# A change to a kernel

A Trainium2 kernel in raw Bass. Each change is traced through the code before it is run; then its result is given, and at the end why.

## The inputs

From the reference program:

~~~python
D_MODEL = 1024
BATCH = 1
SEQ = 2048
DEPTH = 1
MEM_LEN = 256
SB_HEADS = 4
SB_HEAD_DIM = 128
SB_WIDTH = SB_HEADS * SB_HEAD_DIM
Q_BLOCK = 128
POOL_WINDOWS = (2, 4, 8, 16)
POOL_GROUPS = 4
POOL_GROUP_DIM = 128
POOL_WIDTH = POOL_GROUPS * POOL_GROUP_DIM
LRU_BLOCKS = 8
LRU_BLOCK_DIM = 64
LRU_WIDTH = LRU_BLOCKS * LRU_BLOCK_DIM
CONV_WIDTH = 4
LRU_C = 8.0
XA_HEADS = 4
XA_HEAD_DIM = 128
XA_WIDTH = XA_HEADS * XA_HEAD_DIM
N_BRANCH = 4
BRANCH_WIDTH = 512
DN_ALPHA = (2 * DEPTH) ** 0.25
DN_BETA = (8 * DEPTH) ** -0.25
LN_EPS = 1e-5
SPLIT_SIZES = (SB_WIDTH, SB_WIDTH, SB_WIDTH, SB_WIDTH, POOL_WIDTH, POOL_WIDTH, LRU_WIDTH, LRU_WIDTH, XA_WIDTH, XA_WIDTH, N_BRANCH * D_MODEL)
IN_WIDTH = 10 * 512 + N_BRANCH * D_MODEL
kernel_name = 'hybrid_stickbreak_pool_rglru_memxattn'
_drawn_inputs = setup_inputs
def setup_inputs(seed: int = 0) -> dict:
    key = jax.random.key(seed)
    ks = jax.random.split(key, 20)
    f32 = jnp.float32
    nrm = lambda k, shape, fan_in, mult=1.0: jax.random.normal(k, shape, f32) * (fan_in ** -0.5) * mult
    x = jax.random.normal(ks[0], (BATCH, SEQ, D_MODEL), f32)
    mem = jax.random.normal(ks[1], (BATCH, MEM_LEN, D_MODEL), f32)
    w_in = nrm(ks[2], (DEPTH, D_MODEL, IN_WIDTH), D_MODEL)
    w_pool = nrm(ks[3], (DEPTH, POOL_GROUPS, POOL_GROUP_DIM, POOL_GROUP_DIM), POOL_GROUP_DIM)
    pool_scale = 1.0 + 0.02 * jax.random.normal(ks[4], (DEPTH, POOL_WIDTH), f32)
    conv_w = nrm(ks[5], (DEPTH, CONV_WIDTH, LRU_WIDTH), CONV_WIDTH)
    conv_b = 0.01 * jax.random.normal(ks[6], (DEPTH, LRU_WIDTH), f32)
    w_rg = nrm(ks[7], (DEPTH, LRU_BLOCKS, LRU_BLOCK_DIM, LRU_BLOCK_DIM), LRU_BLOCK_DIM)
    b_rg = 0.01 * jax.random.normal(ks[8], (DEPTH, LRU_WIDTH), f32)
    w_ig = nrm(ks[9], (DEPTH, LRU_BLOCKS, LRU_BLOCK_DIM, LRU_BLOCK_DIM), LRU_BLOCK_DIM)
    b_ig = 0.01 * jax.random.normal(ks[10], (DEPTH, LRU_WIDTH), f32)
    a_c = jax.random.uniform(ks[11], (DEPTH, LRU_WIDTH), f32, minval=0.9, maxval=0.999)
    sig = a_c ** (1.0 / LRU_C)
    lru_L = jnp.log(sig) - jnp.log1p(-sig)
    w_mem_kv = nrm(ks[12], (DEPTH, D_MODEL, 2 * XA_WIDTH), D_MODEL)
    w_branch = nrm(ks[13], (DEPTH, N_BRANCH, BRANCH_WIDTH, D_MODEL), BRANCH_WIDTH, DN_BETA)
    w_out = nrm(ks[14], (DEPTH, D_MODEL, D_MODEL), D_MODEL, DN_BETA)
    ln_g = 1.0 + 0.02 * jax.random.normal(ks[15], (DEPTH, D_MODEL), f32)
    ln_b = 0.02 * jax.random.normal(ks[16], (DEPTH, D_MODEL), f32)
    return {'x': x, 'mem': mem, 'w_in': w_in, 'w_pool': w_pool, 'pool_scale': pool_scale,
            'conv_w': conv_w, 'conv_b': conv_b, 'w_rg': w_rg, 'b_rg': b_rg, 'w_ig': w_ig, 'b_ig': b_ig,
            'lru_L': lru_L, 'w_mem_kv': w_mem_kv, 'w_branch': w_branch, 'w_out': w_out,
            'ln_g': ln_g, 'ln_b': ln_b}
def setup_inputs(seed=0):
    import zlib
    import numpy as np
    out = dict(_drawn_inputs(seed))
    spreads = {}
    factors = {'mem': 6.048,
     'pool_scale': 200.0,
     'conv_b': 200.0,
     'b_rg': 200.0,
     'b_ig': 200.0,
     'w_mem_kv': 5.701,
     'ln_g': 23.431,
     'ln_b': 23.421,
     'conv_w': 25.984,
     'w_rg': 64.0,
     'w_ig': 37.592,
     'lru_L': 44.536}
    for name, (base, spread) in spreads.items():
        noise = np.random.default_rng([zlib.crc32(name.encode()), seed]).standard_normal(out[name].shape)
        drawn = base * np.exp(spread * noise) if base else spread * noise
        out[name] = __import__('jax').numpy.asarray(drawn.astype(out[name].dtype))
    for name, factor in factors.items():
        out[name] = (out[name] * factor).astype(out[name].dtype)
    return out
~~~

## The kernel

This version passes the check below. Parts that the changes do not touch are left out, as marked.

~~~python
from contextlib import ExitStack
import concourse.bass as bass
from concourse import mybir
F32 = mybir.dt.float32
F32R = mybir.dt.float32r
ALU = mybir.AluOpType
ACT = mybir.ActivationFunctionType
AX_X = mybir.AxisListType.X
P = 128
SEQ = 2048
D = 1024
MEM = 256
HALVES = 2
T = SEQ // HALVES
C = 512
# ... lines 16 to 43 left out
PIECES = 14
PRODUCTS = 7
B11, T1, B21, T2, B22, T3, T4 = range(0, 14, 2)
NU = 14
PLAIN = {B11: (0, 0), B11 + 1: (2, 0), B21: (4, 0), B21 + 1: (6, 0), B22: (4, 1), B22 + 1: (6, 1)}
PLACE = (0, 1, 2, 3, 8, 9, 4, 5, 6, 7, 10, 11, 12, 13)
SUM_ORDER = ((T1, T1 + 1, T3, T3 + 1, T2, T2 + 1, T4, T4 + 1), (T3, T3 + 1, T1, T1 + 1, T2, T2 + 1, T4, T4 + 1))
HI_ORDER = ((0, 1, 2, 3, 4, 5, 10, 11, 6, 7, 8, 9, 12, 13), (4, 5, 0, 1, 10, 11, 2, 3, 6, 7, 8, 9, 12, 13))
LO_ORDER = ((0, 1, 2, 3, 4, 5, 6, 7, 8, 9, 10, 11, 12, 13), (4, 5, 0, 1, 2, 3, 6, 7, 8, 9, 10, 11, 12, 13))
BLOCKS = C // P
HALF = C // 2
KEPT = 4
LAST = 768
TURN, TAIL = 3, 5
LEAD = ((4, 4, 4, 4), (4, 2, 2, 2))
AHEAD, BESIDE = 6, 3
PROMPT = (4, 5, 8, 9)
def wait_if(engine, semaphore, count):
    if count > 0:
        engine.wait_ge(semaphore, count)
def steps_of(half):
    out = []
    for c in range(NC):
        own = half * NC + c
        for k in range(own, -1, -1):
            for j in range(BLOCKS):
                out.append((c, k, j, C - P * (j + 1) if k == own else 0, k == own, k == 0))
    return out
STEPS = [steps_of(h) for h in range(HALVES)]
NS = [len(s) for s in STEPS]
ENDS = [[max(i for i, step in enumerate(s) if step[0] == c) for c in range(NC)] for s in STEPS]
ND = NC * BLOCKS
def first_step(half, h):
    return half * HEADS * NS[0] + h * NS[half]
def first_group(half, h):
    return first_step(half, h) // BLOCKS
def diagonals(half, h, s):
    return (half * HEADS + h) * ND + sum(step[4] for step in STEPS[half][:s + 1])
def filling(half, h):
    g0 = half * PAIRS
    if h + 1 < HEADS:
        return [(g, i) for g in (g0 + 2 * h + 2, g0 + 2 * h + 3) for i in range(PIECES)]
    return [(g0 + M0, i) for i in range(PIECES)] + [(g0 + M0 + 1, i) for i in range(AHEAD)]
def beside(half, h):
    return [(g, i) for g, i in filling(half, h) if g % PAIRS != M0 + 1 or i < BESIDE]
def with_values(s):
    return s >= TAIL + 2 and s % BLOCKS in (0, BLOCKS - 1)
def share_of(half, s):
    return 1 + (s % BLOCKS == 0) if with_values(s) else 6 if half and s >= NS[half] else 4 if half else 2
def halves_filled(half, h, s):
    n = 2 * len(filling(half, h))
    whole = sum(share_of(half, t) for t in range(NS[half] + TAIL))
    part = sum(share_of(half, t) for t in range(min(s + 1, NS[half] + TAIL)))
    made = 2 * LEAD[half][h] + (n - 2 * LEAD[half][h]) * part // whole
    return made if half else made // 2 * 2
def filled(half, h, s):
    return halves_filled(half, h, s) // 2
def stage_of(g):
    l = g % PAIRS
    for name, first, n in (("head", 0, 0), ("merge", M0, 0), ("pool", POOL0, 1), ("merge", M1, 1), ("lru", LRU0, 2),
                           ("merge", M2, 2), ("xa", XA0, 3), ("merge", M3, 3)):
        if l >= first:
            found = name, n, l - first
    return found
def build(nc, xt, xrow, memt, w8, w4, wgate, wpool, prm, cst, ln_g, ln_b, out):
    with ExitStack() as ctx:
        base = (nc.sbuf_base + 31) // 32 * 32
        KIB = 1024
        def at(name, kib, shape, dt=F32):
            return nc.alloc_sbuf_tensor_at(name, [P] + shape, dt, offset=base + int(kib * KIB))
        def sem(name):
            return ctx.enter_context(nc.semaphore(name))
        XBH = [at(f"XBH{b}", 8 * PLACE[b], [2, C], F32R) for b in range(NU)]
        XBL = [at(f"XBL{b}", 8 * PLACE[b] + 4, [2, C], F32R) for b in range(NU)]
        XBS = {b: at(f"XBS{b}", 8 * PLACE[b] + 4, [2, C]) for b in range(NU) if b not in PLAIN}
        RAW = [at(f"RAW{p}", 112 + 4 * p, [KD, P]) for p in range(2)]
        WH1, WHS, WH2 = at("WH1", 120, [KD, P], F32R), at("WHS", 124, [2 * KD, P], F32R), at("WH2", 132, [4, P], F32R)
        WL1, WLS, WL2 = at("WL1", 134, [KD, P], F32R), at("WLS", 138, [2 * KD, P], F32R), at("WL2", 146, [4, P], F32R)
        SR = at("SR", 138, [2 * KD, P])
        R = 148
# ... lines 124 to 130 stand in the diff
        IDENT = at("IDENT", RC + 1, [P])
        NEVER = at("NEVER", RC + 1.5, [P])
        COUNT = at("COUNT", RC + 2, [len(WINDOWS), HALO])
        PRM = at("PRM", RC + 2.25, [KB, P_ALL])
        HSTATE = at("HSTATE", RC + 2.40625, [KB])
        LHALO = at("LHALO", RC + 2.46875, [KB, 4])
        PHALO = at("PHALO", RC + 2.53125, [KB, HALO])
        SM = at("SM", RC + 2.78125, [32])
        SM2 = at("SM2", RC + 2.90625, [64])
        STATS = at("STATS", RC + 3.15625, [TB, 12])
        ST = [at(f"ST{i}", R + 4 * i, [T]) for i in range(3)]
        STL = [at(f"STL{i}", R + 4 * i, [T], F32R) for i in range(3)]
        KHT = [at(f"KHT{i}", R + 12 + 4 * i, [T], F32R) for i in range(2)]
        QH = at("QH", R + 20, [T], F32R)
        QL = at("QL", R + 24, [T], F32R)
        QR = at("QR", R + 24, [T])
        SHARE = [at(f"SHARE{i}", R + 28 + 2 * i, [C]) for i in range(2)]
        REST = at("REST", R + 32, [BLOCKS, C + 2])
# ... lines 149 to 156 stand in the diff
        PS = [at(f"PS{i}", R + 32 + 4.0625 * i, [HALO + T]) for i in range(2)]
        PLH = at("PLH", R + 40.125, [T], F32R)
        PLL = at("PLL", R + 44.125, [T], F32R)
        PU = at("PU", R + 48.25, [HALO + T])
        PG = [at(f"PG{i}", R + 52.3125 + 4 * i, [T]) for i in range(2)]
        WPR = at("WPR", R, [HEADS, P])
# ... lines 163 to 174 stand in the diff
        PTH = [at(f"PTH{c}", R + k, [MEM // P, C], F32R) for c, k in enumerate((44, 60.25))]
        PTL = [at(f"PTL{c}", R + k, [MEM // P, C], F32R) for c, k in enumerate((0, 64.25))]
        XQL = at("XQL", R + 48, [T], F32R)
        XQR = at("XQR", R + 48, [T])
        AG = [at(f"AG{i}", R + 52 + 4 * i, [T]) for i in range(2)]
        KM = [at(f"KM{i}", R + 68.25 + i, [MEM], F32R) for i in range(2)]
        VM = [at(f"VM{i}", R + k, [MEM // P, P], F32R) for i, k in enumerate((70.25, 28))]
        WO = [[at(f"WO{i}H", 32 * i, [KD, C], F32R), at(f"WO{i}L", 32 * i + 16, [KD, C], F32R)] for i in range(2)]
        MERGED = at("MERGED", 64, [FT, T])
        MH = [at(f"MH{i}", 96 + 4 * i, [KD, P], F32R) for i in range(2)]
        ML = [at(f"ML{i}", 104 + 4 * i, [KD, P], F32R) for i in range(2)]
        LNG = at("LNG", R + 28, [D])
        LNB = at("LNB", R + 16, [D])
        RES = [at(f"RES{i}", R + k, [D]) for i, k in enumerate((20, 64.25, 24))]
        OR = [at(f"OR{i}", k, [KD, P]) for i, k in enumerate((112, 116, 120, 134, 124, 138, 128, 142))]
        XBE = {b: at(f"XBE{b}", R + k, [2, C]) for b, k in ((T3, 0), (T3 + 1, 12), (T1, 4), (T1 + 1, 8))}
        XRAW = [at(f"XRAW{j}", R + 32 + 8 * j, [2, T]) for j in range(KD // 2)]
        CRAW = at("CRAW", 96, [C_ALL])
        MW = at("MW", 32, [MEM_TILES, KD, P])
        MRAW = at("MRAW", R + 8, [KD, MEM])
        KMA = [at(f"KMA{i}", R + 24 + 4 * i, [HEADS, MEM], F32R) for i in range(2)]
        VMA = [at(f"VMA{i}", R + k, [HEADS, MEM // P, P], F32R) for i, k in enumerate((16, 64.25))]
        pk_q = nc.dram_tensor("pk_q", (HALVES, HEADS, P, T), F32).ap()
        pk_k = nc.dram_tensor("pk_k", (HEADS, P, SEQ // C, 2, C), F32).ap()
        pk_v = nc.dram_tensor("pk_v", (HEADS, P, SEQ // P, 2, P), F32).ap()
        pk_y = nc.dram_tensor("pk_y", (2, P, T), F32).ap()
        pk_m = nc.dram_tensor("pk_m", (FT, P, T), F32).ap()
        km_keep = nc.dram_tensor("km_keep", (2, P, HEADS * MEM), F32).ap()
        vm_keep = nc.dram_tensor("vm_keep", (2, P, HEADS * MEM), F32).ap()
        def bank(name, n=1):
            return ctx.enter_context(nc.psum_tensor(name, [P, n * C], F32))
        J = [bank(f"J{i}") for i in range(3)]
        ZZ, JX, AO = bank("ZZ", 2), bank("JX"), bank("AO", 2)
        Z0, Z1, ACC, OB = ZZ[:, 0:C], ZZ[:, C:2 * C], AO[:, 0:C], AO[:, C:2 * C]
        ZB, TB_ = [Z0, Z1], [JX, ACC]
        BR = [[Z0, Z1], [ACC, OB]]
        KBANK = [ACC, OB, JX, J[2]]
        ROWS = J + [JX, Z0, Z1, ACC, OB]
        w_raw, w_hi, s_raw = [sem(f"w_raw{i}") for i in range(2)], sem("w_hi"), sem("s_raw")
        a_lo, s_lo, t_lo = sem("a_lo"), sem("s_lo"), sem("t_lo")
        pr_done, cp_done, ad_done = sem("pr_done"), sem("cp_done"), sem("ad_done")
        x_in, t_raw, x_hi, x_lo = [sem(f"x_in{i}") for i in range(KD // 2)], sem("t_raw"), sem("x_hi"), sem("x_lo")
        big_raw = [sem(f"big_raw{k}") for k in range(FT)]
        c_in, c_made, exp_l, small = sem("c_in"), sem("c_made"), sem("exp_l"), sem("small")
        m_in = [sem(f"m_in{i}") for i in range(2)]
        mk_hi, mk_kept = sem("mk_hi"), sem("mk_kept")
        mk_done, mk_free, mv_done, mv_free = sem("mk_done"), sem("mk_free"), sem("mv_done"), sem("mv_free")
        q_kept, k_kept, y_kept = sem("q_kept"), sem("k_kept"), sem("y_kept")
        v_kept = [sem("v_hi_kept"), sem("v_lo_kept")]
        k_hi, k_lo, q_in, q_hi, q_lo = sem("k_hi"), sem("k_lo"), sem("q_in"), sem("q_hi"), sem("q_lo")
        k_in, v_in = [sem(f"k_in{i}") for i in range(2)], sem("v_in")
        y_back = sem("y_back")
        v_tr, v_hi, v_blk = sem("v_tr"), sem("v_hi"), sem("v_blk")
        z_done, z_masked, share_done = sem("z_done"), sem("z_masked"), sem("share_done")
        scan_done, w_done, ones_made = sem("scan_done"), sem("w_done"), sem("ones_made")
        wt_done, wt_hi, wt_lo, pv_done = sem("wt_done"), sem("wt_hi"), sem("wt_lo"), sem("pv_done")
        sig, sil, y_f, y_hi, y_lo = sem("sig"), sem("sil"), sem("y_f"), sem("y_hi"), sem("y_lo")
        b_raw, b_hi, b_lo = [sem(f"b_raw{i}") for i in range(2)], sem("b_hi"), sem("b_lo")
        branch_done, gate_sig, mu_done, merged = sem("branch_done"), sem("gate_sig"), sem("mu_done"), sem("merged")
        m_kept, mb_in, m_back = [sem(f"m_kept{i}") for i in range(2)], [sem(f"mb_in{i}") for i in range(2)], sem("m_back")
        pw_in, pw_hi, pw_lo = sem("pw_in"), sem("pw_hi"), sem("pw_lo")
        pl_f, pl_hi, pl_lo, mix_done = sem("pl_f"), sem("pl_hi"), sem("pl_lo"), sem("mix_done")
        gw_in, xc_act, xc_f = sem("gw_in"), sem("xc_act"), sem("xc_f")
        gates_done, l_sig, l_act = sem("gates_done"), sem("l_sig"), sem("l_act")
        r_in, i_in, l_in = sem("r_in"), sem("i_in"), sem("l_in")
        l_var, l_root, l_scan = sem("l_var"), sem("l_root"), sem("l_scan")
        km_back, vm_back, xq_hi, xq_lo = sem("km_back"), sem("vm_back"), sem("xq_hi"), sem("xq_lo")
        sc_done, pt_hi, mx_done, ex_done = sem("sc_done"), sem("pt_hi"), sem("mx_done"), sem("ex_done")
        nm_done, tr_done, pt_done, xo_done = sem("nm_done"), sem("tr_done"), sem("pt_done"), sem("xo_done")
        wo_hi = sem("wo_hi")
        wo_dve, wo_pool = sem("wo_dve"), sem("wo_pool")
        mt_hi, mt_lod, mt_lop = sem("mt_hi"), sem("mt_lod"), sem("mt_lop")
        row_done, row_free, stat_done = sem("row_done"), sem("row_free"), sem("stat_done")
        xr_in, ln_in, var_done, std_done = [sem(f"xr_in{i}") for i in range(3)], sem("ln_in"), sem("var_done"), sem("std_done")
        inv_done, scaled, o_ready, o_rest = sem("inv_done"), sem("scaled"), sem("o_ready"), sem("o_rest")
        o_out = [sem(f"o_out{i}") for i in range(3)]
        LN = [SM2[:, 32 + 8 * i:40 + 8 * i] for i in range(2)]
        L_MEAN, L_VAR, L_STD, L_INV = 0, 1, 2, 3
        GLAST = HALVES * PAIRS - 1
        S_END = [first_step(half, HEADS) for half in range(HALVES)]
# ... lines 255 to 279 left out
        def dest(g):
# ... lines 281 to 288 left out
            if kind == "lru":
                return LU_[i % 2][:, 4:], LG[i % 2][:]
# ... lines 291 to 293 left out
        def _(sp):
# ... lines 295 to 313 left out
            def keep_keys(g):
                half, h = g // PAIRS, g % PAIRS // 2
                hh = half * HEADS + h
                for part, of in enumerate((KHT[h % 2], places(half, STL)[1])):
# ... lines 318 to 327 left out
            def load_k(half, h, i):
                n, k = first_group(half, h) + i, STEPS[half][BLOCKS * i][1]
                if i == 0:
                    sp.wait_ge(k_kept, 32 * (half * HEADS + h + 1))
                wait_if(sp, z_done, BLOCKS * (n - 1))
                sp.dma_start(KC[n % 2][:].bitcast(F32), pk_k[h, :, k ^ 1]).then_inc(k_in[n % 2], 16)
            def load_v(half, h, i):
                n, k = first_group(half, h) + i, STEPS[half][BLOCKS * i][1]
# ... lines 336 to 339 left out
                sp.dma_start(VC[:].bitcast(F32), pk_v[h, :, BLOCKS * (k ^ 1):BLOCKS * (k ^ 1) + BLOCKS]).then_inc(v_in, 16)
# ... lines 341 to 358 left out
            def attention(half, h):
# ... lines 360 to 362 left out
                for s in range(ns + TAIL + 1):
# ... lines 364 to 374 left out
                    elif BLOCKS < s <= ns and s % BLOCKS == 0:
                        load_v(half, h, s // BLOCKS - 1)
                    if BLOCKS <= s and s % BLOCKS == 0 and s + BLOCKS < ns:
                        load_k(half, h, s // BLOCKS + 1)
# ... lines 379 to 409 left out
            def order_gates(half, h):
# ... lines 411 to 420 left out
                for dst, src in ((LR[h][lower], first[lower]), (LR[h][upper], second[upper])):
# ... lines 422 to 522 left out
            for half in range(HALVES):
# ... lines 524 to 539 left out
                for n, first in enumerate((POOL0, LRU0, XA0)):
# ... lines 541 to 578 left out
        def _(pe):
# ... lines 580 to 665 left out
            def scores(half, h, s):
                gs = first_step(half, h) + s
                c, k, j, a, diag, end = STEPS[half][s]
                n = gs // BLOCKS
# ... lines 670 to 690 left out
            def values(half, h, i):
# ... lines 692 to 697 left out
                blocks = j + 2 if diag else BLOCKS
                for b in range(blocks):
                    q = P if diag and b == j + 1 else 0
                    mm = pass3(OB[:, j * P + q:j * P + HALF], (VC[:, BLOCKS - 1 - b, 0, :], VC[:, BLOCKS - 1 - b, 1, :]),
                               (WTH[:, gp % 2, b, q:HALF], WTL[:, gp % 2, b, q:HALF]), diag and j == 0 and b == 0)
                mm.then_inc(pv_done, 1)
            def attention(half, h):
# ... lines 705 to 707 left out
                for s in range(ns + TAIL + 1):
                    if s < ns:
                        scores(half, h, s)
                    first = with_values(s) and s < ns + TAIL and s % BLOCKS != 0
                    if first:
                        values(half, h, 2 * ((s - TAIL - 2) // BLOCKS))
                    for k in range(halves_filled(half, h, s - 1), halves_filled(half, h, s)):
                        piece(*fill[k // 2], (k % 2,))
                    if with_values(s) and s < ns + TAIL and not first:
                        values(half, h, 2 * ((s - TAIL - 2) // BLOCKS) + 1)
                    if 0 <= s - TURN < ns:
                        turned(half, h, s - TURN)
            def branch(half, n, i):
                for p in range(2):
# ... lines 722 to 724 left out
                    for k in range(KB):
                        if f == 0:
                            pe.wait_ge(y_lo, (half * NB + n) * KB + k + 1)
                        for m, (w, y) in enumerate(((BH, YH), (BH, YL), (BL, YH))):
# ... lines 729 to 850 left out
        def _(act):
# ... lines 852 to 1041 left out
            def turned_hi(half, h, s):
                gs = first_step(half, h) + s
                c, k, j, a, diag, end = STEPS[half][s]
                n = j + 1 if diag else BLOCKS
# ... lines 1046 to 1171 left out
            def gate_values(half, h):
# ... lines 1173 to 1177 left out
                for b, (dst, made) in enumerate(((Y[HEADS - 1], ZZ), (XC[(h + 1) % 2], AO))):
# ... lines 1179 to 1183 left out
            def decays(half, h):
# ... lines 1185 to 1187 left out
                silu_of(half, 2, h, half * PAIRS + LRU0 + h, LG[h % 2][:])
                r, nsp, once = LR[h][:], PRM[:, h, P_NSPH:P_NSPH + 1], PRM[:, h, P_NSP:P_NSP + 1]
# ... lines 1190 to 1194 left out
                nc.scalar.activation(LA[:], r, ACT.Exp, scale=nsp, bias=nsp).then_inc(l_act, 1)
                act.wait_ge(l_act, 3 * hh + 2)
                nc.scalar.activation(r, r, ACT.Exp, scale=once, bias=once).then_inc(l_act, 1)
            def root(half, h):
                table(SET_SQRT)
                act.wait_ge(l_var, half * HEADS + h + 1)
                r = LR[h][:]
# ... lines 1202 to 1317 left out
        def _(dve):
# ... lines 1319 to 1485 left out
            def remainder(half, h, s):
# ... lines 1487 to 1489 left out
                n, before = C - a, C - STEPS[half][s - BLOCKS][3]
                if h == 0 and s < 2:
                    dve.wait_ge(ones_made, half + 1)
                wait_if(dve, wt_done, gs - BLOCKS + 1)
# ... lines 1494 to 1496 left out
            def turned_lo(half, h, s):
                gs = first_step(half, h) + s
                c, k, j, a, diag, end = STEPS[half][s]
                n, p, q = j + 1 if diag else BLOCKS, gs // 2 % 2, slice(j % 2 * P, (j % 2 + 1) * P)
                dve.wait_ge(wt_hi, gs + 1)
                wait_if(dve, pv_done, gs // 2 - 1)
                V_.tensor_tensor(WTL[:, p, 0:n, q], TB_[gs % 2][:, 0:n * P].rearrange("p (b q) -> p b q", q=P),
                                 WTH[:, p, 0:n, q].bitcast(F32), ALU.subtract).then_inc(wt_lo, 1)
            def output(half, h, c):
                dve.wait_ge(pv_done, 2 * (first_group(half, h) + (ENDS[half][c] + 1) // BLOCKS))
# ... lines 1507 to 1642 left out
            def variance(half, h):
                hh = half * HEADS + h
                dve.wait_ge(l_act, 3 * hh + 3)
                r = LR[h][:]
# ... lines 1647 to 1652 left out
            def recur(half, h):
# ... lines 1654 to 1656 left out
                r = LR[h][:]
                link(V_.scalar_tensor_tensor(r, r, 0.5 * ROOT_DOWN, LI[h][:], ALU.mult, ALU.mult))
                link(V_.tensor_copy(SM2[:, 0:1], HSTATE[:, h:h + 1]))
                link(V_.tensor_tensor_scan(LT[:], LA[:], r, SM2[:, 0:1], ALU.mult, ALU.add))
                V_.tensor_copy(HSTATE[:, h:h + 1], LT[:, T - 1:T]).then_inc(l_scan, 1)
                dve.wait_ge(l_scan, hh + 1)
            def recurred(half, h):
                dve.wait_ge(sil, (half * NB + 2) * KB + h + 1)
                for c in range(NC):
                    s = slice(c * C, (c + 1) * C)
                    V_.tensor_tensor(Y[h][:, s], LT[:, s], Y[h][:, s], ALU.mult).then_inc(y_f, 1)
# ... lines 1668 to 1737 left out
            for half in range(HALVES):
# ... lines 1739 to 1779 left out
                for h in range(HEADS):
                    hooks = {11: lambda: convolve(half, h)}
                    if h:
                        hooks[13] = lambda: (variance(half, h - 1), rest_of_second(g0 + LRU0 + h + 1),
                                             silu(half, 2, h - 1, LG[(h - 1) % 2][:]),
# ... lines 1785 to 1789 left out
                merge(half, 2, {1: lambda: recur(half, HEADS - 2), 5: lambda: recurred(half, HEADS - 2),
                                11: lambda: (variance(half, HEADS - 1),
                                             silu(half, 2, HEADS - 1, LG[(HEADS - 1) % 2][:])),
# ... lines 1793 to 1988 left out
def kernel(**inputs):
# ... lines 1990 to 1995 left out
    order = [j * HEADS + h for h in range(HEADS) for j in range(4)]
# ... lines 1997 to 2007 left out
    for r, name in enumerate(("w_rg", "w_ig")):
# ... lines 2009 to 2021 left out
    for g, w in enumerate(WINDOWS):
# ... lines 2023 to 2033 left out
~~~

## The check

Each version is built for the chip and then run in the instruction-level simulator with its race detector on. The run must end, and the outputs must be finite and agree with the reference within bounds. A version can fail by a data race, a semaphore race, a deadlock, NaN or inf, wrong values, a read of memory that it has not written, or a refusal by the build. The simulator fills memory that was never written with NaN and refuses most reads of bytes that still belong to an earlier tile. The race detector takes semaphore waits and drains, with what follows from them, as order. Queue order serves between TensorE's matmuls and transposes, except in the row-tile case below; on another engine it does not order a compute instruction's write after an earlier compute instruction's read, whatever the distance. It also counts as data races, when nothing orders them, two engines on one PSUM bank and 32-partition quadrant, reads included; two matmuls from different row tiles of one tiling mode into one bank and quadrant; and two Pool instructions in which different Q7 cores both read or both write the same 16 partitions, the cores being counted from each operand's start partition. A wait on an engine's compute instruction covers its earlier compute instructions. Most reads of SBUF or PSUM bytes last written under another tensor's name are refused, padding included.

## Change 1, to the kernel above

~~~diff
--- before.py
+++ after.py
@@ -124,7 +124,7 @@
         RC = R + 71.25
         Y = [at(f"Y{h}", R + k, [T]) for h, k in enumerate((20, 24, 12, 16))]
         YL = [at(f"YL{h}", R + k, [T], F32R) for h, k in enumerate((20, 24, 12, 16))]
-        B = R + 48.03125
+        B = R + 48.125
         BRAW = [at(f"BRAW{i}", B + 2 * i, [KB, P]) for i in range(2)]
         BH = [at(f"BH{i}", B + 4 + 2 * i, [KB, P], F32R) for i in range(2)]
         BL = [at(f"BL{i}", B + 8 + 2 * i, [KB, P], F32R) for i in range(2)]
@@ -149,8 +149,8 @@
         WTH = at("WTH", R + 40.03125, [2, BLOCKS, HALF], F32R)
         KC = [at(f"KC{i}", R + 48.03125 + 4 * i, [2, C], F32R) for i in range(2)]
         KEEP = at("KEEP", R + 56.03125, [2, C + 2])
-        WTL = at("WTL", R + 60.0625, [2, BLOCKS, HALF], F32R)
-        VC = at("VC", R + 68.0625, [BLOCKS, 2, P], F32R)
+        WTL = at("WTL", R + 60.125, [2, BLOCKS, HALF], F32R)
+        VC = at("VC", R + 68.125, [BLOCKS, 2, P], F32R)
         GT = [ST[1], ST[2], ST[0], at("GT3", R + 28, [T])]
         YH = [at(f"YH{h}", R + k, [T], F32R) for h, k in enumerate((40, 32, 36, 44))]
         MB = [at(f"MB{i}", R + 60.25 + 4 * i, [T]) for i in range(2)]
@@ -163,12 +163,12 @@
         WPH = at("WPH", R + 2, [HEADS, P], F32R)
         WPL = at("WPL", R + 28, [HEADS, P], F32R)
         LI_ = [at(f"LI{i}", R + k, [T]) for i, k in enumerate((0, 4, 44.03125))]
-        LR_ = [at(f"LR{i}", R + k, [T]) for i, k in enumerate((28, 8, 52.0625))]
+        LR_ = [at(f"LR{i}", R + k, [T]) for i, k in enumerate((28, 8, 52.125))]
         LI, LR = [LI_[i] for i in (0, 1, 0, 2)], [LR_[i] for i in (0, 1, 0, 2)]
         XC = [at(f"XC{i}", R + 32 + 4 * i, [T]) for i in range(2)]
         LU_ = [at(f"LU{i}", R + k, [4 + T]) for i, k in enumerate((48.03125, 40))]
-        LG = [at(f"LG{i}", R + 52.0625 + 4 * i, [T]) for i in range(2)]
-        LA, LT = at("LA", R + 60.0625, [T]), at("LT", R + 64.0625, [T])
+        LG = [at(f"LG{i}", R + 52.125 + 4 * i, [T]) for i in range(2)]
+        LA, LT = at("LA", R + 60.125, [T]), at("LT", R + 64.125, [T])
         WGR = at("WGR", R + 68.25, [P])
         XQH = at("XQH", R + 32, [T], F32R)
         PR = [at(f"PR{c}", R + 36 + 4 * c, [C // P, MEM]) for c in range(NC)]
~~~

### Trace

**1. Hunks.**
- `B`: R+48.03125 to R+48.125. It moves `BRAW`, `BH` and `BL`, six tiles of 2 KiB.
- `WTL`: 60.0625 to 60.125. `VC`: 68.0625 to 68.125.
- `LR_[2]`, `LG`, `LA` and `LT`: each up by 64 bytes.

No semaphore, shape, bank or loop changes. Below, offsets are KiB above R.

**2. New extents.** With `KB` rows of P floats at the 2 KiB spacing:
- `BRAW` covers 48.125..52.125, `BH` 52.125..56.125, `BL` 56.125..60.125.
- `WTL` is 2\*4\*256\*4 = 8192 bytes, 60.125..68.125. `VC` is 4\*2\*128\*4 = 4096 bytes, 68.125..72.125.
- `LG[0]` and `LR_[2]` cover 52.125..56.125, `LG[1]` 56.125..60.125, `LA` 60.125..64.125, `LT` 64.125..68.125.

All shifts are multiples of 32 bytes, so fp32 element alignment holds.

**3. Does VC run into a constant?** `IDENT` is at RC+1 = 72.25. `VC` ends at 72.125, so 128 bytes remain. `KEEP` is 2\*514\*4 = 4112 bytes, 56.03125..60.046875, below `WTL`. The attention buffers remain disjoint: `WTL` ends where `VC` starts, and `KC` and `KEEP` do not move.

**4. The recurrent stage.** `LU_[0]` covers 48.03125..52.046875, below 52.125. `LA` starts where `LG[1]` ends, `LT` where `LA` ends, and `WGR` starts at 68.25, above 68.125. `LR` picks index 2 only for h=3, where `LG[3 % 2]` is `LG[1]`. `LR_[2]` lies exactly on `LG[0]`, whose last user is h=2, the same pair as before because both moved together. In `decays`, `variance` and `recur` the operands keep their names and order.

**5. The recurrent stage against the branch weights.** `LR_[2]` against `BRAW[1]`: 52.125 against an end of 52.125, no overlap. This one would matter if `BRAW` were fetched while `LR[3]` is live. `LR_[2]` against `BL[0]`: the old 32-byte overlap is gone. `LA` against `BL[1]`: 60.125 against 60.125, none. `LR_[2]` against `BH` overlapped before and still does. `LU_[0]` against `BH[0]` overlapped by 16 bytes and is now clear.

**6. The pool stage.** `PLL` covers 44.125..48.125, so `BRAW[0]` used to lie over its last 96 bytes and now starts at its end. `PU` 48.25..52.3125 meets `BRAW` and `BH[0]` as before. `PG[0]` starts at 52.3125, above `BRAW[1]`. `PG[1]` 56.3125..60.3125 meets `BL`, `WTL` and `LA` as before, but not `BH[1]`.

**7. Memory attention and merge buffers.** `XQL` 48..52 and `AG` 52..60 meet the same `B` tiles as before; `BRAW[1]` already crossed 52. `MB` starts at 60.25, above `BL[1]`. `PTH[1]` 60.25 meets `LA` and `LT` before and after, and `PTL[1]` 64.25 meets `LT` both ways. `KM[0]` at 68.25 remains clear of `LT` and meets only `VC`.

**8. What is newly shared with attention?** `KC[0]` is 48.03125..52.03125, `KC[1]` 52.03125..56.03125. Formerly `BRAW` matched `KC[0]` exactly. Now the last 96 bytes of `BRAW[1]` lie on `KC[1]`, and the last 96 bytes of `BH[1]` lie on `KEEP`. These two pairs are new.

**9. Into attention, half 1.** Groups per head are 3 in half 0 and 7 in half 1, so half 1 starts at group 12: `KC[0]` for n=12, then `KC[1]` for n=13. `load_k` itself waits on `z_done` and `k_kept`. The `KC[0]` load already had to follow the last reads of both `BRAW` tiles, and the `KC[1]` load comes later on the same issuing queue, so a wait made there for the first covers the second. `KEEP` formerly lay on `BL`, which PE reads in the last product `(BL, YH)`; a wait for those matmuls covers the earlier `BH` ones.

**10. Out of attention, half 0.** The groups end at n=11, and half 1 ends at n=39; both use `KC[1]`. A `BRAW[1]` fetch waiting only for group 10 or 38 would race with the scores of the last group. The fetch and its wait stand in left-out lines, so this is undecided by the printed code. `S_END[half]` is the step count after the whole half, which would cover the last group if that wait uses it. For `BH[1]` over `KEEP`, ACT's conversions after its last `turned_hi` would follow the transposes and thus the weights made from `KEEP`; that line is also left out.

**11. Weighing.** No printed line shows a collision, and no boundary inside a stage is crossed. The moves remove overlaps with `PLL`, `LU_[0]` and `LR_[2]`. The riskiest new access is the fetch into `BRAW[1]` over the first 96 bytes of `KC[1]`; for entering attention the `KC[0]`-then-`KC[1]` order of `load_k` closes it, while for leaving it the closing wait is unseen. The forecast is a pass, with a data race as the remaining risk.

Verdict before the run: it passes the check (chance of passing: 77 in 100).

### Result

The version passed the check. It also gave the right result on a Trainium2 chip.

## Why change 1 passed

A near version failed with a data race:

~~~text
RaceCondition: Single-core race (core 0)
WRITE(BRAW1_103) without proper synchronization with prior op WRITE(LR2_160) that updates r_in to 112, but this WRITE only waited on r_in >= 96. Both are SDMA packets (numbered per (queue, engine) ring, over the whole run, in the order their producers registered them): prior is packets on HWDGE queue of SP (qSPDynamicHW) engines 0,1,2,3,4,5,6,7,8,9,10,11,12,13,14,15 (#176 on engine 0); current is packets on HWDGE queue of SP (qSPDynamicHW) engines 0,1,2,3,4,5,6,7,8,9,10,11,12,13,14,15 (#181 on engine 0): the two DMAs spray these bytes over their engines differently (or the simulator does not k [cut]
[cut]
~~~

From that version to this one:

~~~diff
--- before.py
+++ after.py
@@ -164,10 +164,10 @@
         WPL = at("WPL", R + 28, [HEADS, P], F32R)
         LI_ = [at(f"LI{i}", R + k, [T]) for i, k in enumerate((0, 4, 44.03125))]
-        LR_ = [at(f"LR{i}", R + k, [T]) for i, k in enumerate((28, 8, 52.0625))]
+        LR_ = [at(f"LR{i}", R + k, [T]) for i, k in enumerate((28, 8, 52.125))]
         LI, LR = [LI_[i] for i in (0, 1, 0, 2)], [LR_[i] for i in (0, 1, 0, 2)]
         XC = [at(f"XC{i}", R + 32 + 4 * i, [T]) for i in range(2)]
         LU_ = [at(f"LU{i}", R + k, [4 + T]) for i, k in enumerate((48.03125, 40))]
-        LG = [at(f"LG{i}", R + 52.0625 + 4 * i, [T]) for i in range(2)]
-        LA, LT = at("LA", R + 60.0625, [T]), at("LT", R + 64.0625, [T])
+        LG = [at(f"LG{i}", R + 52.125 + 4 * i, [T]) for i in range(2)]
+        LA, LT = at("LA", R + 60.125, [T]), at("LT", R + 64.125, [T])
         WGR = at("WGR", R + 68.25, [P])
         XQH = at("XQH", R + 32, [T], F32R)
~~~

The tight place is the boundary between `BRAW[1]` and `LR_[2]`. With `B = R + 48.125`, `BRAW[1]` starts at R+50.125 and fills 2 KiB, to R+52.125. The line `LR_ = [... enumerate((28, 8, 52.125))]` starts `LR_[2]` exactly there, so no byte is shared.

In the near version that line still said 52.0625, and 64 bytes of the two tiles coincided. Its message names `WRITE(BRAW1_103)` against `WRITE(LR2_160)`. The prior write takes `r_in` to 112, the seventh increment of 16, while the later one waited only for 96. The loop `for dst, src in ((LR[h][lower], ...), (LR[h][upper], ...))` likely makes two DMAs per head, so 112 is the first of the two for h=3, the head that `LR` maps to `LR_[2]`.

Both DMAs are on SP's queue, and that does not order the two writes: the Trainium skill's DMA page says that the completion semaphore is the ordering a kernel author has. The message reports the missing semaphore wait and adds, before it is cut, that the two DMAs spray these bytes over their engines differently, or something that the simulator does not establish.

In the kernel before the change the tiles were also disjoint: `BRAW[1]` ended at 52.03125 and `LR_[2]` began at 52.0625. `LG`, `LA` and `LT` move with it: `LG[1]` and `LA` start where `BH[1]` and `BL[1]` end.

The trace in hindsight. The forecast was right. Step 5 decided it: "52.125 against an end of 52.125, no overlap" is the boundary that the near version broke, although step 11 ranked another pair as riskiest. Step 7 is false in one place: `KM[0]` "meets only `VC`"; it also covers `WGR`, which starts at the same 68.25, and the change moves neither. Step 9 assumes the `KC[0]`-before-`KC[1]` load order at the start of attention, and step 10 leaves the wait before the `BRAW[1]` fetch open; both rest on left-out lines. The pass settles, for the checker, the doubts over `BRAW[1]` on `KC[1]` and `BH[1]` on `KEEP`, 96 bytes each; the printed lines alone do not.

To carry over. When a hand-placed buffer is shifted by a few bytes, recompute its end against every tile that can be live beside it, DMA prefetch targets included. Where two DMA destinations come to overlap, look for a wait on the earlier one's full completion count, since a shared queue does not order them.
